# A change to a kernel

A Trainium2 kernel in raw Bass for eight cores. Each change is traced through the code before it is run; then its result is given, and at the end why.

## The inputs

From the reference program:

~~~python
D_MODEL = 1024
BATCH = 32
SEQ = 2048
DEPTH = 1
DEC_BATCH = 32
DEC_SEQ = 16
PAST_LEN = 2048
CHUNK = 64
LRU_WIDTH = D_MODEL // 2
ATTN_WIDTH = D_MODEL - LRU_WIDTH
HEAD_DIM = 64
N_HEADS = ATTN_WIDTH // HEAD_DIM
N_LRU_BLOCKS = 8
LRU_BLOCK = LRU_WIDTH // N_LRU_BLOCKS
CONV_WIDTH = 4
LRU_C = 8.0
LEFT_CHUNKS = 8
BAND = (LEFT_CHUNKS + 1) * CHUNK
MAX_REL = 128
D_FF = ((8 * D_MODEL // 3 + 255) // 256) * 256
IN_COLS = 2 * LRU_WIDTH + 3 * ATTN_WIDTH
EPS = 1e-6
CACHE_ROWS = min(LEFT_CHUNKS * CHUNK, PAST_LEN)
def setup_inputs(seed: int = 0) -> dict:
    key = jax.random.key(seed)
    ks = jax.random.split(key, 24)
    f32 = jnp.float32
    def nrm(k, shape, s):
        return s * jax.random.normal(k, shape, f32)
    u = jax.random.uniform(ks[14], (DEPTH, LRU_WIDTH), f32, 0.9, 0.999)
    s = u ** (1.0 / LRU_C)
    lam = jnp.log(s) - jnp.log1p(-s)
    return {
        'x_prompt': nrm(ks[0], (BATCH, SEQ, D_MODEL), 1.0),
        'x_sample': nrm(ks[1], (DEC_BATCH, DEC_SEQ, D_MODEL), 1.0),
        'state_conv': nrm(ks[2], (DEPTH, DEC_BATCH, CONV_WIDTH - 1, LRU_WIDTH), 1.0),
        'state_lru': nrm(ks[3], (DEPTH, DEC_BATCH, LRU_WIDTH), 0.5),
        'cache_k': nrm(ks[4], (DEPTH, DEC_BATCH, CACHE_ROWS, N_HEADS, HEAD_DIM), 1.0),
        'cache_v': nrm(ks[5], (DEPTH, DEC_BATCH, CACHE_ROWS, N_HEADS, HEAD_DIM), 1.0),
        'norm_mix': 1.0 + nrm(ks[6], (DEPTH, D_MODEL), 0.05),
        'w_in': nrm(ks[7], (DEPTH, D_MODEL, IN_COLS), D_MODEL ** -0.5),
        'conv_w': nrm(ks[8], (DEPTH, CONV_WIDTH, LRU_WIDTH), CONV_WIDTH ** -0.5),
        'conv_b': nrm(ks[9], (DEPTH, LRU_WIDTH), 0.02),
        'lru_wa': nrm(ks[10], (DEPTH, N_LRU_BLOCKS, LRU_BLOCK, LRU_BLOCK), LRU_BLOCK ** -0.5),
        'lru_ba': nrm(ks[11], (DEPTH, LRU_WIDTH), 0.02),
        'lru_wx': nrm(ks[12], (DEPTH, N_LRU_BLOCKS, LRU_BLOCK, LRU_BLOCK), LRU_BLOCK ** -0.5),
        'lru_bx': nrm(ks[13], (DEPTH, LRU_WIDTH), 0.02),
        'lru_lambda': lam,
        'rel_bias': nrm(ks[15], (DEPTH, N_HEADS, 2 * MAX_REL + 1), 0.1),
        'norm_lru_out': 1.0 + nrm(ks[16], (DEPTH, LRU_WIDTH), 0.05),
        'norm_attn_out': 1.0 + nrm(ks[17], (DEPTH, ATTN_WIDTH), 0.05),
        'w_out': nrm(ks[18], (DEPTH, D_MODEL, D_MODEL), D_MODEL ** -0.5),
        'norm_ffn': 1.0 + nrm(ks[19], (DEPTH, D_MODEL), 0.05),
        'w_gate': nrm(ks[20], (DEPTH, D_MODEL, D_FF), D_MODEL ** -0.5),
        'w_up': nrm(ks[21], (DEPTH, D_MODEL, D_FF), D_MODEL ** -0.5),
        'w_down': nrm(ks[22], (DEPTH, D_FF, D_MODEL), D_FF ** -0.5),
        'norm_final': 1.0 + nrm(ks[23], (D_MODEL,), 0.05),
    }
~~~

## The kernel

This version passes the check below. Parts that the changes do not touch are left out, as marked.

~~~python
import numpy as np
from contextlib import ExitStack
import concourse.bass as bass
import concourse.mybir as mybir
from concourse.bass_utils import run_bass_kernel_spmd
F32 = mybir.dt.float32
BF16 = mybir.dt.bfloat16
AF = mybir.ActivationFunctionType
ALU = mybir.AluOpType
D = 1024
LW = 512
DFF = 2816
NF = 22
INC = 2560
EPS = 1e-6
# ... lines 16 to 24 left out
B_DN = list(range(19, 25))
NBLK = 25
NFW = 5
NMW = 5
# ... lines 29 to 35 stand in the diff
    for s in range(NSEQ):
        for t in range(NT):
            tiles.append(dict(kind="p", s=s, t=t, nb=4, nr=128, ntok=512, nseg=1, L=512, last=(t == NT - 1),
                              row0=s * SEQ + t * 512, woff=(t % 2) * 512, vblk=[(4 * t + b) % 8 for b in range(4)]))
    tiles.append(dict(kind="s", s=0, t=0, nb=1, nr=NS * DSEQ, ntok=NS * DSEQ, nseg=NS, L=DSEQ, last=True, row0=0,
# ... lines 41 to 55 left out
def rounds_of(T, NS):
# ... lines 57 to 60 left out
    for i, (m, hg, kb, fst, lst) in enumerate(us):
        if fst or len(out[-1]) == 3:
            out.append([])
        out[-1].append(i)
    return out + [[]]
def plan_of(T, NS):
# ... lines 67 to 89 stand in the diff
                put(25 + 7 * sq + half, "ckx", sq, half)
                put(26 + 7 * sq + half, "ck", sq, half)
            for i in range(4):
                put((28, 30, 31, 32)[i] + 7 * sq, "att", 4 * sq + i)
            put(29 + 7 * sq, "cv", sq, 0)
            put(30 + 7 * sq, "cv", sq, 1)
# ... lines 96 to 123 stand in the diff
    dt = lambda n, s, k="ExternalInput", d=F32: nc.dram_tensor(n, s, d, kind=k).ap()
    xp = dt("x_prompt", [NSEQ * SEQ, D])
    xs = dt("x_sample", [NS * DSEQ, D])
    state_conv = dt("state_conv", [NS, 3, LW])
    state_lru = dt("state_lru", [NS, LW])
# ... lines 129 to 162 left out
    tiles = tiles_of(NSEQ, SEQ, NS, DSEQ)
    J = len(tiles)
    BLK, UN, GRP, KV, LAST = [0], [0], [0], [0], [0]
    for T in tiles:
# ... lines 167 to 173 stand in the diff
    plans = [plan_of(T, NS) for T in tiles]
# ... lines 175 to 181 stand in the diff
        fn[bank] += 1
    def take_m(key, nbank):
# ... lines 184 to 189 stand in the diff
        for s in range(NSLOTS):
            now += 1
            if p >= 2 and s < tiles[p - 2]["nb"]:
                xturn["n3", p - 2, s] = len(xturn)
            if p < J and 5 <= s < 5 + tiles[p]["nb"]:
                xload_at[p, s - 5] = now
# ... lines 196 to 203 left out
                        for b in range(tiles[j]["nb"]):
# ... lines 205 to 209 left out
            for step in mix(p, s):
                nbank = 3 if tiles[p]["kind"] == "p" else 2
# ... lines 212 to 214 left out
                elif kind == "ga":
                    take_m(("ga", p, a[0], 0), nbank)
                    take_m(("ga", p, a[0], 1), nbank)
                elif kind == "att":
                    for i in rounds[p][a[0]]:
                        take_m(("s", p, i), nbank)
                if kind in ("sq1", "sq2"):
                    xturn["t" + kind[2], p, a[0]] = len(xturn)
# ... lines 223 to 240 stand in the diff
    for sq in range(NS):
        for half in range(2):
            order += [(slot0 + (28 + 7 * (sq - 1) + half if sq else 10), 2, half, ("ck", sq, half)),
                      (slot0 + (31 + 7 * (sq - 1) + half if sq else 10), 3, half, ("cv", sq, half))]
    order = [o[3] for o in sorted(order, key=lambda o: o[:3])]
    with ExitStack() as es:
        sb = lambda n, s, d=F32: es.enter_context(nc.sbuf_tensor(n, s, d))
        sem = lambda n: es.enter_context(nc.semaphore(n))
# ... lines 249 to 251 left out
        actT = sb("actT", [128, 8, 512], BF16)
        ffnT = sb("ffnT", [128, 8, 512], BF16)
        hT = sb("hT", [128, NF, 512], BF16)
        tmp = sb("tmp", [128, 2, 4, 512])
        upre = sb("upre", [128, 4, 515])
        gbuf = sb("gbuf", [128, 4, 512])
# ... lines 258 to 260 left out
        ucb = sb("ucb", [128, 2, 512], BF16)
        y2 = sb("y2", [128, 2, 512], BF16)
        pT = sb("pT", [128, 4, 512], BF16)
        ya = sb("ya", [128, 4, 512])
        yab = sb("yab", [128, 2, 512], BF16)
        xsb = sb("xsb", [128, 2, D], BF16)
        biasT = sb("biasT", [128, 3, 8, 128], BF16)
        biasN = sb("biasN", [64, 8, 64], BF16)
        scr = sb("scr", [128, 2, 512])
        gfin = sb("gfin", [128, D])
        gw = sb("gw", [128, 2, 4, 128], BF16)
        ident = sb("ident", [128, 128], BF16)
        ones = sb("ones", [128, 2], BF16)
# ... lines 274 to 279 stand in the diff
        psM = [pp("psM%d" % i) for i in range(3)]
        psO = pp("psO")
        CW = lambda j, c: cst[:, j * 4 + c: j * 4 + c + 1]
# ... lines 283 to 288 left out
        EM05 = cst[:, 40:41]
        EP05 = cst[:, 41:42]
        CBH = cst[:, 48:56]
        with ExitStack() as es1:
# ... lines 293 to 299 left out
            u_misc, u_e0, u_e1, u_e2 = sem("u_misc"), sem("u_e0"), sem("u_e1"), sem("u_e2")
            u_stg, u_wsc = [sem("u_stg0"), sem("u_stg1")], [sem("u_wsc0"), sem("u_wsc1")]
            u_gst, u_mask, u_bn, u_id, u_half, u_lam, u_ext, u_b, u_cvt_act, u_cvt_dve = (
                sem("u_" + n) for n in ("gst", "mask", "bn", "id", "half", "lam", "ext", "b", "cvt_act", "cvt_dve"))
# ... lines 304 to 362 left out
            def _(sp):
# ... lines 364 to 407 left out
            def _(g):
# ... lines 409 to 432 left out
            def _(v):
# ... lines 434 to 453 left out
                for blk in range(NBLK):
# ... lines 455 to 457 left out
                    for k, (iv, ov, gain) in enumerate(views(blk)):
                        if not on_act(parts[blk] + k):
                            if gain is None:
                                v.tensor_copy(out=ov, in_=iv).then_inc(u_cvt_dve, 1)
                            else:
                                v.tensor_scalar(out=ov, in0=iv, scalar1=gain, scalar2=None,
                                                op0=ALU.mult).then_inc(u_cvt_dve, 1)
            @block.scalar
            def _(a):
# ... lines 467 to 470 left out
                for blk in range(NBLK):
# ... lines 472 to 474 left out
                    for k, (iv, ov, gain) in enumerate(views(blk)):
                        if on_act(parts[blk] + k):
                            a.activation(out=ov, in_=iv, func=AF.Copy,
                                         scale=1.0 if gain is None else gain).then_inc(u_cvt_act, 1)
        block = es.enter_context(nc.Block())
        s_f = [sem("f%d" % i) for i in range(NFW)]
        s_m = [sem("m%d" % i) for i in range(NMW)]
        s_x = [sem("x%d" % b) for b in range(4)]
# ... lines 483 to 489 stand in the diff
        m_filled = [sem("m_filled%d" % i) for i in range(3)]
        m_taken = [sem("m_taken%d" % i) for i in range(3)]
        p_pv, p_dn = sem("p_pv"), sem("p_dn")
        a_sq1, a_ucb, a_gsq, a_e1, a_e2, a_tg, a_sqrt, a_sqA, a_sq2, a_tanh, a_sq3, a_cv = (
# ... lines 494 to 509 stand in the diff
        def wait_filled(e, key):
            e.wait_ge(m_filled[mturn[key][0]], mturn[key][1] + 1)
        def wait_taken(e, key):
            e.wait_ge(m_taken[mturn[key][0]], mturn[key][1] + 1)
        def wait_ffilled(e, key):
            e.wait_ge(f_filled[fturn[key][0]], fturn[key][1] + 1)
        def wait_ftaken(e, key):
            e.wait_ge(f_taken[fturn[key][0]], fturn[key][1] + 1)
        def wait_xsb(e, key):
            i = xturn[key] - 2
            if i >= 0:
                old = xorder[i]
                if old[0] == "n3":
                    e.wait_ge(a_sq3, BLK[old[1]] + old[2] + 1)
# ... lines 524 to 526 left out
        def _(pe):
            def free(key):
                if mturn[key][1]:
                    pe.wait_ge(m_taken[mturn[key][0]], mturn[key][1])
                return mturn[key][0]
            def f_free(key):
                if fturn[key][1]:
                    pe.wait_ge(f_taken[fturn[key][0]], fturn[key][1])
# ... lines 535 to 547 left out
            def feed_forward(j, s):
                T = tiles[j]
                nb, nr, TS, ck = T["nb"], T["nr"], slice(0, T["ntok"]), chunk(j, s)
                if ck[0] in "gu":
# ... lines 552 to 557 left out
                    wv = fw[:, fslot[j, "gu", f] % NFW, :].rearrange("p (g k c) -> p g k c", g=2, k=8)
# ... lines 559 to 563 left out
                else:
                    _, half, c = ck
# ... lines 566 to 570 left out
                    wv = w.rearrange("p (k c) -> p k c", c=512)
                    for b in range(nb):
# ... lines 573 to 575 left out
                        for kf in (2 * c, 2 * c + 1):
                            i = pe.matmul(psF[t][0:nr, :], lhsT=hT[:, kf, b * 128:b * 128 + nr], rhs=wv[:, kf % 4, :],
                                          start=(kf == 0), stop=(kf == NF - 1))
                        if c == 10:
                            i.then_inc(f_filled[t], 1)
                        elif b == nb - 1 and c % 2:
# ... lines 582 to 588 stand in the diff
                    m_loaded(p, "in", m // 2)
                wv = mw[:, mslot[p, "in", m // 2] % NMW, :].rearrange("p (a k c) -> p a k c", a=2, k=8)
                t = free(("in", p, m))
                for k in range(8):
                    i = pe.matmul(psM[t][:, TS], lhsT=wv[:, m % 2, k, :], rhs=actT[:, k, TS], start=(k == 0), stop=(k == 7))
                i.then_inc(m_filled[t], 1)
            def rows(p, T, which, b):
# ... lines 596 to 600 left out
                for k in range(8):
                    wv = mw[:, mslot[p, which, k // 4] % NMW, :].rearrange("p (k c) -> p k c", k=4)
# ... lines 603 to 605 left out
            def gates(p, T, c):
                TS = slice(0, T["ntok"])
# ... lines 608 to 621 left out
            def scores(p, T, u):
                m, hg, kb, _, _ = units[p][u]
# ... lines 624 to 642 left out
                                  skip_group_check=True)
                i.then_inc(m_filled[t], 1)
            def values(p, T, u):
# ... lines 646 to 656 stand in the diff
                        pe.wait_ge(a_cv, 4 * m + kb + 1)
                wait_taken(pe, ("s", p, u))
                ov = o[:, 0:260].rearrange("p (h d) -> p h d", h=4)
                for jj in range(4):
                    i = pe.matmul(ov[0:w, jj, :], lhsT=pT[0:nk, (UN[p] + u) % 4, jj * w:(jj + 1) * w],
                                  rhs=vext[0:nk, vb, hg * 4 + jj, 0:65], start=(fst and jj == 0), stop=(lst and jj == 3),
                                  skip_group_check=True)
                i.then_inc(p_pv, 1)
            def attention(p, T, i):
                if i == 0:
# ... lines 667 to 674 stand in the diff
                for u in rounds[p][i]:
                    if T["kind"] == "s" and u % 8 == 0 and u < 8 * NS:
                        for half in range(2):
                            wait_taken(pe, ("ck", p, u // 8, half))
                    scores(p, T, u)
            def y_transposes(p, T, b):
                nr = T["nr"]
                pe.wait_ge(d_yab, BLK[p] + b + 1)
# ... lines 683 to 687 left out
            def out(p, T, b, half):
                nr = T["nr"]
                if b == 0 and half == 0:
                    pe.wait_ge(d_yl, 4 * p + 4)
                    for i in range(4):
                        m_loaded(p, "out", i)
                if half == 0:
                    wait_taken(pe, ("tA", p, b))
# ... lines 696 to 703 stand in the diff
                    if p:
                        feed_forward(p - 1, s)
                    for kind, *a in mix(p, s):
                        T = tiles[p]
                        if kind == "t1":
# ... lines 709 to 728 left out
        def _(a):
            def feed_forward(j, s):
                ck, TS = chunk(j, s), slice(0, tiles[j]["ntok"])
# ... lines 732 to 738 left out
            def square3(j, b):
                nr, q = tiles[j]["nr"], xturn["n3", j, b] % 2
# ... lines 741 to 743 left out
                a.activation(out=xsb[0:nr, q, :], in_=X[0:nr, j % 2, b, :], func=AF.Square,
                             accum_out=st[0:nr, SS3 + b:SS3 + b + 1]).then_inc(a_sq3, 1)
            def square1(p, T, b):
                nr, q = T["nr"], xturn["t1", p, b] % 2
                a.wait_ge(s_x[b], 16 * (p + 1))
                wait_xsb(a, ("t1", p, b))
                a.activation(out=xsb[0:nr, q, :], in_=X[0:nr, p % 2, b, :], func=AF.Square,
                             accum_out=st[0:nr, SS1 + b:SS1 + b + 1]).then_inc(a_sq1, 1)
            def evict(key, dst, n, nr, b):
                if b % 2 == 0:
                    t = bank(key)
                    wait_filled(a, key)
                    a.activation(out=dst[:, :, b * 128:b * 128 + nr], in_=bf8(t)[:, 0:n, 0:nr],
                                 func=AF.Copy).then_inc(m_taken[t], 1)
            def project(p, T, m):
                TS, c, t = slice(0, T["ntok"]), m % 4, bank(("in", p, m))
                wait_filled(a, ("in", p, m))
                if m < 4:
                    if p:
# ... lines 763 to 773 stand in the diff
                    a.activation(out=qT[64:128, 2 * c + 1, TS], in_=psM[t][64:128, TS],
                                 func=AF.Copy).then_inc(m_taken[t], 1)
                else:
                    a.activation(out=kT[:, c, T["woff"]:T["woff"] + T["ntok"]], in_=psM[t][:, TS],
                                 func=AF.Copy).then_inc(m_taken[t], 1)
            def rows(p, T, which, b):
                nr, t = T["nr"], bank((which, p, b))
                wait_filled(a, (which, p, b))
                if which == "v":
                    i = a.activation(out=vext[0:nr, T["vblk"][b], :, 0:64],
                                     in_=psM[t][0:nr, :].rearrange("p (h d) -> p h d", h=8), func=AF.Copy)
# ... lines 785 to 798 stand in the diff
                if c >= 2:
                    wait_filled(a, ("ga", p, c - 2, 1))
                a.activation(out=ucb[:, c % 2, TS], in_=V(T, c, 4), func=AF.Copy).then_inc(a_ucb, 1)
            def gelu_square(p, T, c):
                TS = slice(0, T["ntok"])
# ... lines 804 to 811 stand in the diff
                a.activation(out=V(T, c, 1), in_=V(T, c, 1), func=AF.Tanh).then_inc(a_tg, 1)
            def gates(p, T, c):
                TS = slice(0, T["ntok"])
                tr, ti = bank(("ga", p, c, 0)), bank(("ga", p, c, 1))
                wait_filled(a, ("ga", p, c, 0))
                a.wait_ge(d_gl, 4 * p + c + 1)
                a.activation(out=V(T, c, 1), in_=psM[tr][:, TS], func=AF.Tanh, bias=HBA(c),
                             scale=0.5).then_inc(m_taken[tr], 1)
                wait_filled(a, ("ga", p, c, 1))
                if 4 * p + c - 1 > 0:
                    a.wait_ge(d_scan, 4 * p + c - 1)
                a.activation(out=V(T, c, 2), in_=psM[ti][:, TS], func=AF.Tanh, bias=HBX(c),
                             scale=0.5).then_inc(m_taken[ti], 1)
                wait_taken(a, ("ga", p, c, 0))
# ... lines 826 to 828 left out
            def root(p, T, c):
# ... lines 830 to 873 left out
                wait_xsb(a, ("t2", p, b))
# ... lines 875 to 878 left out
                    if p >= 2 and s < tiles[p - 2]["nb"]:
# ... lines 880 to 920 left out
        def _(v):
            def feed_forward(j, s):
                T, ck, TS = tiles[j], chunk(j, s), slice(0, tiles[j]["ntok"])
# ... lines 924 to 934 left out
                elif ck[0] == "d" and ck[2] == 10:
                    half = ck[1]
                    for b in range(nb):
# ... lines 938 to 940 left out
                        v.tensor_tensor(out=xh, in0=psF[t][0:nr, :], in1=xh, op=ALU.add).then_inc(f_taken[t], 1)
            def final(j, b):
                nr = tiles[j]["nr"]
                v.wait_ge(g_r3, BLK[j] + b + 1)
                v.scalar_tensor_tensor(out=X[0:nr, j % 2, b, :], in0=X[0:nr, j % 2, b, :], scalar=st[0:nr, R3 + b:R3 + b + 1],
                                       in1=gfin[0:nr, :], op0=ALU.mult, op1=ALU.mult).then_inc(d_y, 1)
            def scale(key, rcol, ready, at, done, par, nr, b):
                v.wait_ge(ready, at)
                v.tensor_scalar(out=xsb[0:nr, xturn[key] % 2, :], in0=X[0:nr, par, b, :],
                                scalar1=st[0:nr, rcol + b:rcol + b + 1], scalar2=None, op0=ALU.mult).then_inc(done, 1)
            def evict(key, dst, n, nr, b):
                if b % 2:
                    t = bank(key)
                    wait_filled(v, key)
                    v.tensor_copy(out=dst[:, :, b * 128:b * 128 + nr], in_=bf8(t)[:, 0:n, 0:nr]).then_inc(m_taken[t], 1)
            def conv(p, T, c):
                L = T["L"]
                V4 = seg(T, V(T, c, 4))
                wait_taken(v, ("in", p, c))
                if T["kind"] == "s":
                    v.wait_ge(s_state, 16 * (4 * NS + 4))
# ... lines 962 to 974 stand in the diff
                for i, k in enumerate((2, 1, 0)):
                    v.wait_ge(d_cv, n + i + 1)
                    v.scalar_tensor_tensor(out=V4, in0=uv(T, c)[:, :, k:k + L], scalar=CW(k, c), in1=V4, op0=ALU.mult,
                                           op1=ALU.add).then_inc(d_cv, 1)
            def gelu(p, T, c):
                TS = slice(0, T["ntok"])
                v.wait_ge(a_tg, 4 * p + c + 1)
                v.scalar_tensor_tensor(out=gbuf[:, c, TS], in0=V(T, c, 1), scalar=1.0, in1=gbuf[:, c, TS], op0=ALU.add,
                                       op1=ALU.mult).then_inc(d_gl, 1)
            def gate(p, T, c):
                wait_taken(v, ("ga", p, c, 1))
                v.wait_ge(d_cv, 16 * p + 4 * c + 4)
                v.scalar_tensor_tensor(out=V(T, c, 2), in0=V(T, c, 2), scalar=1.0, in1=V(T, c, 4), op0=ALU.add,
                                       op1=ALU.mult).then_inc(d_iu, 1)
            def scan(p, T, c):
                TS = slice(0, T["ntok"])
                V1, V2, V3, V4 = (V(T, c, k) for k in (1, 2, 3, 4))
                v.wait_ge(a_sqrt, 4 * p + c + 1)
                v.wait_ge(d_iu, 4 * p + c + 1)
                v.tensor_tensor(out=V2, in0=V2, in1=V1, op=ALU.mult).then_inc(d_b, 1)
                v.wait_ge(d_b, 4 * p + c + 1)
                if p:
                    v.wait_ge(g_hp, 4 * (p - 1) + c + 1)
                for sg in range(T["nseg"]):
                    i = v.tensor_tensor_scan(out=seg(T, V4)[:, sg, :], data0=seg(T, V3)[:, sg, :],
                                             data1=seg(T, V2)[:, sg, :], initial=hprev[:, c, sg:sg + 1], op0=ALU.mult,
# ... lines 1001 to 1009 stand in the diff
                wait_filled(v, ("ssl", p, pr))
                if pr == 0:
                    v.tensor_scalar(out=st[0:nr, SL0:SL0 + nb], in0=psM[t][0:nr, 0:nb], scalar1=1.0 / LW, scalar2=EPS,
                                    op0=ALU.mult, op1=ALU.add).then_inc(m_taken[t], 1)
                else:
                    wait_taken(v, ("ssl", p, 0))
                    v.scalar_tensor_tensor(out=st[0:nr, TLC:TLC + nb], in0=psM[t][0:nr, 0:nb], scalar=1.0 / LW,
                                           in1=st[0:nr, SL0:SL0 + nb], op0=ALU.mult, op1=ALU.add).then_inc(m_taken[t], 1)
            def finish(p, T, u):
                m, hg, kb, _, lst = units[p][u]
                if not lst:
                    return
                nq, o, g = (128, psO, GRP[p] + 2 * m + hg) if T["kind"] == "p" else (64, (psO, psM[2])[hg], GRP[p] + hg)
                b = m if T["kind"] == "p" else 0
                ov = o[0:nq, 0:260].rearrange("p (h d) -> p h d", h=4)
                r = st[0:nq, RS + hg * 4:RS + hg * 4 + 4]
# ... lines 1026 to 1037 stand in the diff
                                scalar2=None, op0=ALU.mult).then_inc(d_yab, 1)
            def residual(p, T, b, half):
                nr, t = T["nr"], bank(("o", p, b, half))
                xh = X[0:nr, p % 2, b, half * 512:(half + 1) * 512]
                wait_filled(v, ("o", p, b, half))
                v.scalar_tensor_tensor(out=xh, in0=psM[t][0:nr, :], scalar=st[0:nr, RL + b:RL + b + 1], in1=xh,
                                       op0=ALU.mult, op1=ALU.add).then_inc(m_taken[t], 1)
# ... lines 1045 to 1053 left out
                    if p >= 2 and 1 <= s <= tiles[p - 2]["nb"]:
# ... lines 1055 to 1087 left out
        def _(g):
            def rsqrt(nr, ss, tc, rc, ready, at, mid, done):
                g.wait_ge(ready, at)
                g.tensor_scalar(out=st[0:nr, tc:tc + 1], in0=st[0:nr, ss:ss + 1], scalar1=1.0 / D, scalar2=EPS, op0=ALU.mult,
                                op1=ALU.add).then_inc(mid, 1)
                g.wait_ge(mid, at)
                g.tensor_tensor(out=st[0:nr, rc:rc + 1], in0=st[0:nr, tc:tc + 1], in1=EM05[0:nr, :], op=ALU.pow).then_inc(done, 1)
            def store(j, b):
                T = tiles[j]
                nr, r0 = T["nr"], T["row0"] + b * 128
                g.wait_ge(d_y, BLK[j] + b + 1)
                g.dma_start(out=(y_prompt if T["kind"] == "p" else y_sample)[r0:r0 + nr, :],
                            in_=X[0:nr, j % 2, b, :]).then_inc(s_y[b], 16)
            def history(p, T, c):
                if T["last"]:
                    wait_taken(g, ("in", p, c))
                    if T["kind"] == "s":
                        g.wait_ge(s_state, 16 * (4 * NS + 4))
                    for sg in range(T["nseg"]):
                        dst = (prompt_conv[T["s"]] if T["kind"] == "p" else sample_conv[sg])[:, c * 128:(c + 1) * 128]
                        g.dma_start(out=dst.rearrange("j p -> p j"), in_=uv(T, c)[:, sg, T["L"]:T["L"] + 3],
                                    **NCD).then_inc(s_conv[c], 16)
                if T["kind"] == "p":
                    g.wait_ge(d_cv, 16 * p + 4 * c + 4)
                    if T["last"]:
                        g.memset(upre[:, c, 0:3], 0.0).then_inc(g_hist, 1)
                    else:
# ... lines 1115 to 1127 stand in the diff
                g.tensor_scalar(out=V1, in0=V1, scalar1=C1, scalar2=C0, op0=ALU.mult, op1=ALU.add).then_inc(g_g1, 1)
                g.wait_ge(g_g1, 4 * p + c + 1)
                g.tensor_tensor(out=V1, in0=V1, in1=gbuf[:, c, 0:T["ntok"]], op=ALU.mult).then_inc(g_g2, 1)
            def after_scan(p, T, c):
                TS, nseg, L = slice(0, T["ntok"]), T["nseg"], T["L"]
# ... lines 1133 to 1141 stand in the diff
                    g.tensor_copy(out=hprev[:, c, 0:1], in_=V4[:, T["ntok"] - 1:T["ntok"]]).then_inc(g_hp, 1)
                g.wait_ge(d_yl, 4 * p + c + 1)
                if c >= 2:
# ... lines 1145 to 1151 stand in the diff
                g.tensor_tensor(out=st[0:nr, RL:RL + nb], in0=st[0:nr, TLC:TLC + nb],
# ... lines 1153 to 1170 stand in the diff
                g.memset(pT[:, U % 4, 0:256], 0.0).then_inc(g_z, 1)
            for p in range(J + 2):
                for s in range(NSLOTS):
                    if p >= 2 and s < tiles[p - 2]["nb"]:
                        n = BLK[p - 2] + s + 1
                        rsqrt(tiles[p - 2]["nr"], SS3 + s, T3C + s, R3 + s, a_sq3, n, g_t3, g_r3)
                    if p >= 2 and 1 <= s <= tiles[p - 2]["nb"]:
                        store(p - 2, s - 1)
                    for kind, *x in mix(p, s):
# ... lines 1180 to 1190 left out
                        elif kind == "rl":
                            lru_scale(p, T)
                        elif kind == "att" and T["kind"] == "s":
                            for u in rounds[p][x[0]]:
# ... lines 1195 to 1201 stand in the diff
            for b in range(4):
# ... lines 1203 to 1209 stand in the diff
                if what == "f":
                    (j, kind, *at), _, _ = f_loads[x[0]]
                    if x[0] >= NFW:
                        last = f_loads[x[0] - NFW][1]
                        if isinstance(last, int):
                            sp.wait_ge(p_dn, last)
                        else:
                            wait_ffilled(sp, last)
# ... lines 1218 to 1220 left out
                    else:
                        half, i = at
                        w = 2048 if i < 5 else 1024
                        src = wsc[B_DN[i]][:, half * w:(half + 1) * w]
# ... lines 1225 to 1231 stand in the diff
                    src = wsc[blk][:, (i % 2) * 2048:(i % 2 + 1) * 2048]
                    sp.dma_start(out=mw[:, x[0] % NMW, :], in_=src).then_inc(s_m[x[0] % NMW], 16)
                elif what == "x":
                    p, b = x
                    T = tiles[p]
                    if p >= 2:
                        sp.wait_ge(s_y[b], 16 * (p - 1))
                    r0 = T["row0"] + b * 128
# ... lines 1240 to 1245 stand in the diff
                        sp.wait_ge(g_hp, 4 * (J - 1))
                        for sg in range(NS):
                            sp.dma_start(out=upre[:, c, sg * 19:sg * 19 + 3],
                                         in_=state_conv[sg][:, c * 128:(c + 1) * 128].rearrange("j p -> p j"),
                                         **NCD).then_inc(s_state, 16)
                        sp.dma_start(out=hprev[:, c, 0:NS], in_=state_lru[:, c * 128:(c + 1) * 128].rearrange("s p -> p s"),
                                     **NCD).then_inc(s_state, 16)
                elif what == "ck":
# ... lines 1254 to 1256 left out
                    elif J >= 3:
                        sp.wait_ge(s_y[1 + half], 16 * (J - 2))
                    sp.dma_start(out=cstK(half), in_=cache_k[sq][half * 256:(half + 1) * 256, :].rearrange("(c p) f -> p c f", p=128)
                                 ).then_inc(s_ck[half], 16)
                elif what == "cv":
# ... lines 1262 to 1264 left out
                    elif half == 0 and J >= 3:
                        sp.wait_ge(s_y[3], 16 * (J - 2))
                    elif half == 1:
                        sp.wait_ge(d_yab, BLK[J - 1])
# ... lines 1269 to 1272 left out
def kernel(**inputs):
    NC = 8
    B, SEQ, _ = inputs["x_prompt"].shape
    DB, DSEQ, _ = inputs["x_sample"].shape
    NSEQ = B // NC
    NS = DB // NC
    key = (NSEQ, SEQ, NS, DSEQ)
    if key not in _CACHE:
# ... lines 1281 to 1312 left out
~~~

## The check

Each version is built for the chip and then run in the instruction-level simulator with its race detector on. The run must end, and the outputs must be finite and agree with the reference within bounds. A version can fail by a data race, a semaphore race, a deadlock, NaN or inf, wrong values, a read of memory that it has not written, or a refusal by the build. The simulator fills memory that was never written with NaN and refuses most reads of bytes that still belong to an earlier tile.

## Change 1, to the kernel above

~~~diff
--- before.py
+++ after.py
@@ -29,7 +29,8 @@
 NSLOTS = 66
 SS1, R1, SS2, R2, SS3, R3, SSA, SL0, RL, SCA = (0, 4, 8, 12, 16, 20, 24, 28, 32, 36)
 T1C, T2C, T3C, TAC, TLC, RS, SQL = (40, 44, 48, 52, 56, 60, 68)
-IN_ORDER = [8, 9, 10, 11, 12, 13, 14, 15, 0, 1, 4, 5, 2, 3, 6, 7]
+IN_ORDER = {"p": [0, 1, 4, 5, 2, 3, 6, 7, 8, 9, 10, 11, 12, 13, 14, 15],
+            "s": [8, 9, 10, 11, 12, 13, 14, 15, 0, 1, 4, 5, 2, 3, 6, 7]}
 def tiles_of(NSEQ, SEQ, NS, DSEQ):
     NT = SEQ // 512
     tiles = []
@@ -67,23 +68,22 @@
     plan = [[] for _ in range(NSLOTS)]
     def put(s, *step):
         plan[s].append(step)
+    prompt = T["kind"] == "p"
     for b in range(T["nb"]):
-        put(10 + b, "sq1", b)
-        put(11 + b, "xs1", b)
-        put(12 + b, "t1", b)
-    for i, m in enumerate(IN_ORDER[:8]):
-        put(16 + i, "in", m)
+        put(11 + b, "sq1", b)
+        put(12 + b, "xs1", b)
+        put(14 + b, "t1", b)
+    for i, m in enumerate(IN_ORDER[T["kind"]]):
+        put(18 + i if prompt else 16 + i + 4 * (i >= 8), "in", m)
     for b in range(T["nb"]):
-        put(24 + b, "v", b)
+        put(34 + b if prompt else 24, "v", b)
         if T["last"]:
-            put(24 + b, "k", b)
-    for i, m in enumerate(IN_ORDER[8:]):
-        put(28 + i, "in", m)
-    if T["kind"] == "p":
+            put(19 + b if prompt else 24, "k", b)
+    if prompt:
         for i in range(len(rounds_of(T, NS))):
-            put(28 + i, "att", i)
+            put(34 + i, "att", i)
         for m in range(4):
-            put(45 if m == 3 else 33 + 4 * m, "sqA", m)
+            put(39 + 4 * m, "sqA", m)
     else:
         for sq in range(NS):
             for half in range(2):
@@ -96,28 +96,29 @@
         put(54, "att", 4 * NS)
         put(55, "att", 4 * NS + 1)
         put(56, "sqA", 0)
+    l = 0 if prompt else 10
     for pr in range(2):
         for q in range(2):
             c = 2 * pr + q
-            put((29, 39)[pr] + q, "conv", c)
-            put((30, 40)[pr] + q, "ucb", c)
-            put((31, 38)[pr] + q, "gelA", c)
-            put((33, 40)[pr] + q, "gelB", c)
-            put((34, 41)[pr] + q, "ga", c)
-            put((36, 43)[pr], "root", c)
-            put((37, 44)[pr] + q, "scan", c)
-        put((40, 47)[pr], "ssl", pr)
-    put(47, "rl")
-    s = 48 if T["kind"] == "p" else 56
-    put(s, "sca")
+            put(l + (19, 29)[pr] + q, "conv", c)
+            put(l + (21, 31)[pr] + q, "ucb", c)
+            put(l + (21, 28)[pr] + q, "gelA", c)
+            put(l + (23, 30)[pr] + q, "gelB", c)
+            put(l + (24, 32)[pr] + q, "ga", c)
+            put(l + (26, 34)[pr], "root", c)
+            put(l + (27, 35)[pr] + q, "scan", c)
+        put(l + (31, 39)[pr], "ssl", pr)
+    put(l + 39, "rl")
     for b in range(T["nb"]):
-        put(s + 1 + b, "yab", b)
-        put(s + 2 + b, "tA", b)
-        put(s + 3 + b, "o", b, 0)
-        put(s + 3 + b, "o", b, 1)
-        put(s + 4 + b, "sq2", b)
-        put(s + 6 + b, "xs2", b)
-        put(s + 7 + b, "t2", b)
+        s = 39 + 4 * b if prompt else 56
+        put(s, "sca", b)
+        put(s + 1, "yab", b)
+        put(s + 2, "tA", b)
+        put(s + 3, "o", b, 0)
+        put(s + 4 if prompt else s + 3, "o", b, 1)
+        put(s + 5, "sq2", b)
+        put(s + 7, "xs2", b)
+        put(s + 8, "t2", b)
     return plan
 def build(NSEQ, SEQ, NS, DSEQ=16):
     nc = bass.Bass("TRN2", target_bir_lowering=False)
@@ -167,7 +168,7 @@
         BLK.append(BLK[-1] + T["nb"])
         UN.append(UN[-1] + len(units_of(T, NS)))
         GRP.append(GRP[-1] + (8 if T["kind"] == "p" else 2))
-        KV.append(KV[-1] + (2 * T["nb"] if T["last"] else 0))
+        KV.append(KV[-1] + (T["nb"] if T["last"] else 0))
         LAST.append(LAST[-1] + T["last"])
     units = [units_of(T, NS) for T in tiles]
     rounds = [rounds_of(T, NS) for T in tiles]
@@ -175,7 +176,7 @@
     mix = lambda p, s: plans[p][s] if p < J else []
     def chunk(j, s):
         return ("gu"[s % 2], s // 2) if s < 2 * NF else ("d", (s - 2 * NF) // 11, (s - 2 * NF) % 11)
-    fturn, mturn, xturn, fn, mn, mlast = {}, {}, {}, [0] * 4, [0] * 3, 0
+    fturn, mturn, mpos, xturn, fn, mn, mlast = {}, {}, {}, {}, [0] * 4, [0] * 3, 0
     f_loads, m_loads, now = [], [], 0
     def take_f(key, bank):
         fturn[key] = (bank, fn[bank])
@@ -184,6 +185,7 @@
         nonlocal mlast
         mlast = (mlast + 1) % nbank
         mturn[key] = (mlast, mn[mlast])
+        mpos[key] = now
         mn[mlast] += 1
     xload_at = {}
     for p in range(J + 2):
@@ -223,18 +225,18 @@
                 if kind == "ckx":
                     xturn["ck", p, a[0], a[1]] = len(xturn)
                 if kind == "in" and a[0] % 2 == 0:
-                    m_loads.append([(p, "in", a[0] // 2), ("in", p, a[0] + 1), now + 1])
+                    m_loads.append([(p, "in", a[0] // 2), ("in", p, a[0] + 1)])
                 if kind in ("v", "k") and a[0] == 0:
                     for half in range(2):
-                        m_loads.append([(p, kind, half), (kind, p, tiles[p]["nb"] - 1), now + tiles[p]["nb"] - 1])
+                        m_loads.append([(p, kind, half), (kind, p, tiles[p]["nb"] - 1)])
                 if kind == "o" and a == (0, 0):
                     for half in range(4):
-                        m_loads.append([(p, "out", half), ("o", p, tiles[p]["nb"] - 1, 1), now + tiles[p]["nb"] - 1])
+                        m_loads.append([(p, "out", half), ("o", p, tiles[p]["nb"] - 1, 1)])
     xorder = list(xturn)
     fslot = {l[0]: i for i, l in enumerate(f_loads)}
     mslot = {l[0]: i for i, l in enumerate(m_loads)}
     order = [(f_loads[i - NFW][2] if i >= NFW else 0, 1, i, ("f", i)) for i in range(len(f_loads))]
-    order += [(m_loads[i - NMW][2] if i >= NMW else 0, 0, i, ("m", i)) for i in range(len(m_loads))]
+    order += [(mpos[m_loads[i - NMW][1]] if i >= NMW else 0, 0, i, ("m", i)) for i in range(len(m_loads))]
     order += [(xload_at[p, b] if p >= 1 else 0, -1, b, ("x", p, b)) for p, b in xload_at]
     slot0 = xload_at[J - 1, 0] - 5
     order += [(slot0 + 5, -2, 0, ("state",))]
@@ -274,6 +276,7 @@
         cst = sb("cst", [128, 64])
         st = sb("st", [128, 96])
         hprev = sb("hprev", [128, 4, 4])
+        hlast = sb("hlast", [128, 4, 4])
         gains = sb("gains", [128, 3, 8])
         pp = lambda n: es.enter_context(nc.psum_tensor(n, [128, 512], F32))
         psF = [pp("psF%d" % i) for i in range(4)]
@@ -483,7 +486,7 @@
         s_y = [sem("y%d" % b) for b in range(4)]
         s_conv = [sem("conv%d" % c) for c in range(4)]
         s_lru = [sem("lru%d" % c) for c in range(4)]
-        s_kv, s_state = sem("kv"), sem("state")
+        s_k, s_v, s_state = sem("k"), sem("v"), sem("state")
         s_ck, s_cv = [sem("ck%d" % h) for h in range(2)], [sem("cv%d" % h) for h in range(2)]
         f_filled = [sem("f_filled%d" % i) for i in range(4)]
         f_taken = [sem("f_taken%d" % i) for i in range(4)]
@@ -494,16 +497,20 @@
             sem("a_" + n) for n in ("sq1", "ucb", "gsq", "e1", "e2", "tg", "sqrt", "sqA", "sq2", "tanh", "sq3", "cv"))
         d_xs1, d_cv, d_iu, d_gl, d_b, d_scan, d_yl, d_rc, d_fin, d_ssl, d_yab, d_xs2, d_y, d_ck = (
             sem("d_" + n) for n in ("xs1", "conv", "iu", "gl", "b", "scan", "yl", "rc", "fin", "ssl", "yab", "xs2", "y", "ck"))
-        g_t1, g_r1, g_hist, g_g1, g_g2, g_hp, g_y2, g_rl, g_sql, g_ta, g_sa, g_sca, g_t2, g_r2, g_t3, g_r3, g_z = (
+        g_t1, g_r1, g_hist, g_g1, g_g2, g_hp, g_y2, g_rl, g_sql, g_ta, g_sa, g_sca, g_t2, g_r2, g_t3, g_r3, g_z, g_hl = (
             sem("g_" + n) for n in ("t1", "r1", "hist", "g1", "g2", "hp", "y2", "rl", "sql", "ta", "sa", "sca", "t2",
-                                    "r2", "t3", "r3", "z"))
+                                    "r2", "t3", "r3", "z", "hl"))
         uv = lambda T, c: upre[:, c, 0:T["nseg"] * (3 + T["L"])].rearrange("p (s l) -> p s l", s=T["nseg"])
         seg = lambda T, V: V.rearrange("p (s l) -> p s l", s=T["nseg"])
         bf8 = lambda bank: psM[bank][:].bitcast(BF16).rearrange("p (k c) -> p k c", k=8)
         bank = lambda key: mturn[key][0]
         fbank = lambda key: fturn[key][0]
         V = lambda T, c, k: tmp[:, c % 2, k - 1, 0:T["ntok"]]
-        kvst = lambda which, b, nr: tmp[0:nr, 1 if which == "k" else 0, b, :]
+        yv = lambda c: gbuf[:, c, :].bitcast(BF16)[:, 0:512]
+        def kvst(T, which, b):
+            if which == "k":
+                return ya[0:T["nr"], b, :]
+            return upre[0:T["nr"], b, 3:515] if T["kind"] == "p" else ya[0:T["nr"], 3, :]
         xpar = (J - 1) % 2
         cstK = lambda half: X[:, xpar, 1 + half, :].rearrange("p (c f) -> p c f", c=2)
         cstV = lambda half: X[:, xpar, 3, :].rearrange("p (c f) -> p c f", c=2) if half == 0 else ya[:, 1:3, :]
@@ -582,7 +589,7 @@
                             i.then_inc(p_dn, 1)
             def project(p, T, m):
                 TS = slice(0, T["ntok"])
-                if m == IN_ORDER[0]:
+                if m == (8 if T["kind"] == "s" else 0):
                     for b in range(T["nb"]):
                         wait_taken(pe, ("t1", p, b))
                 if m % 2 == 0:
@@ -646,11 +653,14 @@
                 m, hg, kb, fst, lst = units[p][u]
                 if T["kind"] == "p":
                     nk, w, vb, o = 128, 128, (4 * T["t"] + m - 4 + kb) % 8, psO
-                    if fst and GRP[p] + 2 * m + hg:
-                        pe.wait_ge(d_fin, GRP[p] + 2 * m + hg)
+                    if fst:
+                        wait_taken(pe, ("v", p, m))
+                        if GRP[p] + 2 * m + hg:
+                            pe.wait_ge(d_fin, GRP[p] + 2 * m + hg)
                 else:
                     nk, w, vb, o = 128 if m < NS else 64, 64, kb, (psO, psM[2])[hg]
                     if fst:
+                        wait_taken(pe, ("v", p, 0))
                         pe.wait_ge(d_fin, GRP[p])
                         pe.wait_ge(m_taken[2], mn[2])
                     if m < NS:
@@ -667,8 +677,6 @@
                     for c in range(4):
                         wait_taken(pe, ("in", p, 8 + c))
                         wait_taken(pe, ("in", p, 12 + c))
-                    for b in range(T["nb"]):
-                        wait_taken(pe, ("v", p, b))
                 if i:
                     for u in rounds[p][i - 1]:
                         values(p, T, u)
@@ -696,8 +704,10 @@
                 t = free(("o", p, b, half))
                 for k in range(8):
                     wv = mw[:, mslot[p, "out", k // 2] % NMW, :].rearrange("p (k c) -> p k c", k=2)
-                    i = pe.matmul(psM[t][0:nr, :], lhsT=actT[:, k, b * 128:b * 128 + nr],
-                                  rhs=wv[:, k % 2, half * 512:(half + 1) * 512], start=(k == 0), stop=(k == 7))
+                    yT = yv(k) if k < 4 else actT[:, k, :]
+                    i = pe.matmul(psM[t][0:nr, :], lhsT=yT[:, b * 128:b * 128 + nr],
+                                  rhs=wv[:, k % 2, half * 512:(half + 1) * 512],
+                                  start=(k == 0), stop=(k == 7))
                 i.then_inc(m_filled[t], 1)
             for p in range(J + 1):
                 for s in range(NSLOTS):
@@ -763,11 +773,12 @@
                         a.wait_ge(g_hist, 4 * (p - 1) + c + 1)
                     if LAST[p]:
                         a.wait_ge(s_conv[c], 16 * LAST[p])
+                        a.wait_ge(s_v, 16 * KV[p])
                     a.activation(out=uv(T, c)[:, :, 3:3 + T["L"]], in_=seg(T, psM[t][:, TS]),
                                  func=AF.Copy).then_inc(m_taken[t], 1)
                 elif m < 8:
                     if p:
-                        a.wait_ge(d_yl, 4 * (p - 1) + c + 1)
+                        wait_filled(a, ("o", p - 1, tiles[p - 1]["nb"] - 1, 1))
                     a.activation(out=gbuf[:, c, TS], in_=psM[t][:, TS], func=AF.Copy).then_inc(m_taken[t], 1)
                 elif m < 12:
                     a.activation(out=qT[0:64, 2 * c, TS], in_=psM[t][0:64, TS], func=AF.Copy)
@@ -785,14 +796,12 @@
                     if not T["last"]:
                         i.then_inc(m_taken[t], 1)
                 if T["last"]:
-                    if which == "v" and b == 0 and p:
-                        a.wait_ge(d_yl, 4 * p)
-                        a.wait_ge(g_hp, 4 * p)
-                        if LAST[p]:
-                            for c in range(4):
-                                a.wait_ge(s_lru[c], 16 * LAST[p])
-                            a.wait_ge(s_kv, 16 * KV[p])
-                    a.activation(out=kvst(which, b, nr), in_=psM[t][0:nr, :], func=AF.Copy).then_inc(m_taken[t], 1)
+                    if which == "k" or T["kind"] == "s":
+                        a.wait_ge(d_yab, BLK[p])
+                    else:
+                        a.wait_ge(d_cv, 16 * p + 16)
+                        a.wait_ge(s_conv[b], 16 * (LAST[p] + T["nseg"]))
+                    a.activation(out=kvst(T, which, b), in_=psM[t][0:nr, :], func=AF.Copy).then_inc(m_taken[t], 1)
             def conv_copy(p, T, c):
                 TS = slice(0, T["ntok"])
                 a.wait_ge(d_cv, 16 * p + 4 * c + 4)
@@ -804,8 +813,6 @@
                 wait_taken(a, ("in", p, 4 + c))
                 if 4 * p + c - 1 > 0:
                     a.wait_ge(d_b, 4 * p + c - 1)
-                if T["last"] and c < 2:
-                    a.wait_ge(s_kv, 16 * KV[p + 1])
                 a.activation(out=V(T, c, 1), in_=gbuf[:, c, TS], func=AF.Square).then_inc(a_gsq, 1)
             def gelu_tanh(p, T, c):
                 a.wait_ge(g_g2, 4 * p + c + 1)
@@ -962,13 +969,6 @@
                 if 4 * p + c - 1 > 0:
                     v.wait_ge(d_yl, 4 * p + c - 1)
                     v.wait_ge(g_hp, 4 * p + c - 1)
-                if c < 2:
-                    if LAST[p]:
-                        v.wait_ge(s_lru[c + 2], 16 * LAST[p])
-                    if T["last"]:
-                        v.wait_ge(s_kv, 16 * KV[p + 1])
-                elif T["last"]:
-                    v.wait_ge(s_lru[c - 2], 16 * (LAST[p] + T["nseg"]))
                 n = 16 * p + 4 * c
                 v.tensor_scalar(out=V4, in0=uv(T, c)[:, :, 3:3 + L], scalar1=CW(3, c), scalar2=CB(c), op0=ALU.mult,
                                 op1=ALU.add).then_inc(d_cv, 1)
@@ -1001,9 +1001,7 @@
                                              op1=ALU.add)
                 i.then_inc(d_scan, 1)
                 v.wait_ge(d_scan, 4 * p + c + 1)
-                if c == 0:
-                    wait_filled(v, ("in", p, IN_ORDER[-1]))
-                v.scalar_tensor_tensor(out=actT[:, c, TS], in0=gbuf[:, c, TS], scalar=0.5, in1=V4, op0=ALU.mult,
+                v.scalar_tensor_tensor(out=yv(c)[:, TS], in0=gbuf[:, c, TS], scalar=0.5, in1=V4, op0=ALU.mult,
                                        op1=ALU.mult).then_inc(d_yl, 1)
             def sum_squares(p, T, pr):
                 nb, nr, t = T["nb"], T["nr"], bank(("ssl", p, pr))
@@ -1026,12 +1024,14 @@
                 v.wait_ge(p_pv, UN[p] + u + 1)
                 v.reciprocal(out=r, in_=ov[:, :, 64]).then_inc(d_rc, 1)
                 v.wait_ge(d_rc, g + 1)
+                if T["last"]:
+                    v.wait_ge(s_k, 16 * KV[p + 1])
                 v.tensor_tensor(out=ya[0:nq, b, hg * 256:(hg + 1) * 256].rearrange("p (h d) -> p h d", h=4),
                                 in0=ov[:, :, 0:64], in1=r.unsqueeze(2).to_broadcast([nq, 4, 64]),
                                 op=ALU.mult).then_inc(d_fin, 1)
             def scale_y(p, T, b):
                 nr = T["nr"]
-                v.wait_ge(g_sca, p + 1)
+                v.wait_ge(g_sca, BLK[p] + b + 1)
                 if b >= 2:
                     wait_filled(v, ("tA", p, b - 2))
                 v.tensor_scalar(out=yab[0:nr, b % 2, :], in0=ya[0:nr, b, :], scalar1=st[0:nr, SCA + b:SCA + b + 1],
@@ -1115,13 +1115,12 @@
                         g.tensor_copy(out=upre[:, c, 0:3], in_=upre[:, c, 512:515]).then_inc(g_hist, 1)
             def rows(p, T, which, b):
                 if T["last"]:
-                    nr = T["nr"]
                     wait_taken(g, (which, p, b))
                     if T["kind"] == "p":
                         dst = (prompt_v if which == "v" else prompt_k)[T["s"]][b * 128:(b + 1) * 128, :]
                     else:
                         dst = (sample_v if which == "v" else sample_k)[:, :]
-                    g.dma_start(out=dst, in_=kvst(which, b, nr)).then_inc(s_kv, 16)
+                    g.dma_start(out=dst, in_=kvst(T, which, b)).then_inc(s_k if which == "k" else s_v, 16)
             def gelu_poly(p, T, c):
                 V1 = V(T, c, 1)
                 g.wait_ge(a_gsq, 4 * p + c + 1)
@@ -1133,9 +1132,13 @@
                 V4 = V(T, c, 4)
                 g.wait_ge(d_scan, 4 * p + c + 1)
                 if T["last"]:
+                    if LAST[p]:
+                        g.wait_ge(s_lru[c], 16 * LAST[p])
+                    g.tensor_copy(out=hlast[:, c, 0:nseg], in_=seg(T, V4)[:, :, L - 1]).then_inc(g_hl, 1)
+                    g.wait_ge(g_hl, 4 * LAST[p] + c + 1)
                     for sg in range(nseg):
                         dst = (prompt_lru[T["s"]] if T["kind"] == "p" else sample_lru[sg])[c * 128:(c + 1) * 128]
-                        g.dma_start(out=dst.rearrange("(p o) -> p o", o=1), in_=seg(T, V4)[:, sg, L - 1:L],
+                        g.dma_start(out=dst.rearrange("(p o) -> p o", o=1), in_=hlast[:, c, sg:sg + 1],
                                     **NCD).then_inc(s_lru[c], 16)
                     g.memset(hprev[:, c, 0:1], 0.0).then_inc(g_hp, 1)
                 else:
@@ -1145,7 +1148,7 @@
                     wait_filled(g, ("ssl", p, 0))
                 elif p:
                     wait_filled(g, ("ssl", p - 1, 1))
-                g.tensor_tensor(out=y2[:, c % 2, TS], in0=actT[:, c, TS], in1=actT[:, c, TS], op=ALU.mult).then_inc(g_y2, 1)
+                g.tensor_tensor(out=y2[:, c % 2, TS], in0=yv(c)[:, TS], in1=yv(c)[:, TS], op=ALU.mult).then_inc(g_y2, 1)
             def lru_scale(p, T):
                 nb, nr = T["nb"], T["nr"]
                 wait_taken(g, ("ssl", p, 1))
@@ -1153,18 +1156,18 @@
                                 in1=EM05[0:nr, :].to_broadcast([nr, nb]), op=ALU.pow).then_inc(g_rl, 1)
                 g.tensor_tensor(out=st[0:nr, SQL:SQL + nb], in0=st[0:nr, TLC:TLC + nb],
                                 in1=EP05[0:nr, :].to_broadcast([nr, nb]), op=ALU.pow).then_inc(g_sql, 1)
-            def attention_scale(p, T):
-                nb, nr = T["nb"], T["nr"]
-                g.wait_ge(a_sqA, BLK[p] + nb)
-                g.tensor_scalar(out=st[0:nr, TAC:TAC + nb], in0=st[0:nr, SSA:SSA + nb], scalar1=1.0 / LW, scalar2=EPS,
-                                op0=ALU.mult, op1=ALU.add).then_inc(g_ta, 1)
-                g.wait_ge(g_ta, p + 1)
-                g.tensor_tensor(out=st[0:nr, SCA:SCA + nb], in0=st[0:nr, TAC:TAC + nb],
-                                in1=EM05[0:nr, :].to_broadcast([nr, nb]), op=ALU.pow).then_inc(g_sa, 1)
-                g.wait_ge(g_sa, p + 1)
+            def attention_scale(p, T, b):
+                nr, n = T["nr"], BLK[p] + b + 1
+                g.wait_ge(a_sqA, n)
+                g.tensor_scalar(out=st[0:nr, TAC + b:TAC + b + 1], in0=st[0:nr, SSA + b:SSA + b + 1], scalar1=1.0 / LW,
+                                scalar2=EPS, op0=ALU.mult, op1=ALU.add).then_inc(g_ta, 1)
+                g.wait_ge(g_ta, n)
+                g.tensor_tensor(out=st[0:nr, SCA + b:SCA + b + 1], in0=st[0:nr, TAC + b:TAC + b + 1], in1=EM05[0:nr, :],
+                                op=ALU.pow).then_inc(g_sa, 1)
+                g.wait_ge(g_sa, n)
                 g.wait_ge(g_sql, p + 1)
-                g.tensor_tensor(out=st[0:nr, SCA:SCA + nb], in0=st[0:nr, SCA:SCA + nb], in1=st[0:nr, SQL:SQL + nb],
-                                op=ALU.mult).then_inc(g_sca, 1)
+                g.tensor_tensor(out=st[0:nr, SCA + b:SCA + b + 1], in0=st[0:nr, SCA + b:SCA + b + 1],
+                                in1=st[0:nr, SQL + b:SQL + b + 1], op=ALU.mult).then_inc(g_sca, 1)
             def clear(p, u):
                 U = UN[p] + u
                 g.wait_ge(p_pv, U - 3)
@@ -1195,7 +1198,7 @@
                                 if units[p][u][0] < NS:
                                     clear(p, u)
                         elif kind == "sca":
-                            attention_scale(p, T)
+                            attention_scale(p, T, x[0])
                         elif kind == "sq2":
                             rsqrt(T["nr"], SS2 + x[0], T2C + x[0], R2 + x[0], a_sq2, BLK[p] + x[0] + 1, g_t2, g_r2)
             n_p = LAST[J - 1]
@@ -1203,7 +1206,8 @@
                 g.wait_ge(s_y[b], 16 * (J if b == 0 else J - 1))
                 g.wait_ge(s_conv[b], 16 * (n_p + NS))
                 g.wait_ge(s_lru[b], 16 * (n_p + NS))
-            g.wait_ge(s_kv, 16 * KV[J])
+            g.wait_ge(s_k, 16 * KV[J])
+            g.wait_ge(s_v, 16 * KV[J])
         @block.sync
         def _(sp):
             for what, *x in order:
@@ -1225,7 +1229,7 @@
                     w = src.shape[1]
                     sp.dma_start(out=fw[:, x[0] % NFW, 0:w], in_=src).then_inc(s_f[x[0] % NFW], 16)
                 elif what == "m":
-                    (p, kind, i), _, _ = m_loads[x[0]]
+                    (p, kind, i), _ = m_loads[x[0]]
                     if x[0] >= NMW:
                         wait_filled(sp, m_loads[x[0] - NMW][1])
                     blk = {"in": B_IN[i // 2], "v": B_INV, "k": B_INK, "out": B_OUT[i // 2 % 2]}[kind]
@@ -1240,6 +1244,7 @@
                     sp.dma_start(out=X[0:T["nr"], p % 2, b, :], in_=(xp if T["kind"] == "p" else xs)[r0:r0 + T["nr"], :]
                                  ).then_inc(s_x[b], 16)
                 elif what == "state":
+                    sp.wait_ge(s_v, 16 * KV[J - 1])
                     for c in range(4):
                         sp.wait_ge(g_hist, 4 * (J - 1))
                         sp.wait_ge(s_conv[c], 16 * LAST[J - 1])
~~~

### Trace

1. The diff, in order.
- `IN_ORDER` becomes a dict per tile kind; prompt tiles project 0..7 before q and k.
- `plan_of`: new slots for sq1/xs1/t1, in, v, k, att, sqA and the LRU steps; `sca` per block; o half 1 one slot later.
- `KV` counts one DMA per block; `mpos` records slots and replaces the third field of `m_loads`.
- New SBUF `hlast`; `s_kv` splits into `s_k`, `s_v`; new `g_hl`.
- `yv(c)`: bf16 view of the first half of `gbuf[:, c]`, replacing `actT[:, 0:4]` for the LRU output; `kvst` moves from `tmp` to `ya` (k) and `upre` or `ya` (v).
- PE: first-projection test, waits for v moved into `values`, `out` reads `yv`.
- ACT: waits for `upre`, `gbuf` and the staging.
- DVE: waits on `s_lru`/`s_kv` removed, scan writes `yv`, finish waits `s_k`, `scale_y` waits per block.
- Pool: `hlast` copy, `y2` from `yv`, per-block attention scale.
- SP: weight order and the state wait.

2. Front of a prompt tile. sq1 runs at 11..14, xs1 at 12..15, t1 at 14..17; `xsb` has two buffers. Does sq1(2) at slot 13 hang, since `wait_xsb` looks back two turns to t1(0), which PE issues at slot 14? PE's t1(0) needs xs1(0) from DVE slot 12, which needs sq1(0) from ACT slot 11; neither needs ACT past 13. sq1(3) at 14 likewise looks to t1(1) at PE slot 15, fed by xs1(1) at DVE 13. PE's feed-forward at 14 and 15 uses one of four psF banks per slot, so its reuse points to slots 10 and 11. The chain has no cycle through printed lines.

3. Weights. For a prompt tile that is not last, the loads are in 0..7 (needed 18, 20, ..., 32), v 8..9 (34), out 10..13 (42). Load 10 reuses load 5, last used at 29; load 13 reuses load 8, released at 37; the next tile's first five are released at 37 or 55. A last tile inserts k: in0, k0, k1, in2, in1, in3, in4... The releases are 19, 22, 22, 21, 23, so the sort on `mpos` puts load 8 before 6 and 7. Does that mix semaphores? Each load uses `s_m[x[0] % NMW]` and its own `mw` slot: 8, 6 and 7 are slots 3, 1 and 2. Needs (26, 28, 30) lie after the releases. In the sample tile v1 reuses in's first pair (17) and out reuses 24, 29, 31, 33 before 59. This closes.

4. `out` reads `yv(k)` for k below 4. DVE writes it with `in0=gbuf[:, c, TS]`, fp32, and `out=yv(c)[:, TS]`, bf16, in one instruction. Does the write overtake the read? Element i is written at byte 2i and read at byte 4i, so writes trail reads. The hazard that the Trainium skill's VectorE page gives for overlap is the 2-port modes, which need a single source; this instruction has two tensor inputs. The bitcast gives 1024 bf16 columns, of which 512 are used; bf16 in SBUF is legal for Pool, PE and DVE.

5. Reuse of `gbuf`. The next tile's copy waits `wait_filled(a, ("o", p - 1, ..., 1))`. Is Pool's read for `y2` covered? PE's ssl for pair 1 (slot 39) consumes `y2` before out (42); the wait on it stands in left-out lines that the diff does not alter. The removed `IN_ORDER[-1]` wait guarded a write of `actT` by scan, which no longer occurs; tA evictions follow a filled bank whose transposes come after all projections and v rows in PE order. The TensorE page says MATMULs start and complete in program order.

6. LRU slots. c=0: conv 19, ucb 21, gelA 21, gelB 23, ga 24, root 26, scan 27; in 0 and in 4 are at 18 and 20. c=2: conv 29 waits `d_yl` and `g_hp` at 4p+1, given by scan 0 at 27. gelA 2 at 28 waits `d_b` at 4p+1, also from scan 0. c=3: gelA 29 and conv 30 wait on scan 1 at 28. ga 2 at 32 waits `d_scan` at 4p+1. `after_scan` for c=2 (35) waits ssl 0 (31), which needs y2 of c=0,1 only. No forward dependency.

7. `tmp` and `hlast`. Removed waits protected DMAs reading `tmp`. The lru DMA now reads `hlast`, copied under `g_hl`, then `g.wait_ge(g_hl, 4 * LAST[p] + c + 1)`: first last tile 1..4, second 5..8, matching four increments per last tile. The memset raising `g_hp` comes after that wait, so conv's wait on `g_hp` covers the read of V4. Reuse waits `s_lru[c]` at 16*LAST[p]; each prompt last tile adds one DMA per c. The copy's shapes are [128, nseg] on both sides.

8. k staging in `ya`. ACT waits `d_yab` at BLK[p], so all earlier blocks are scaled, and sqA preceded each through `a_sqA`, `g_sca`. finish overwrites `ya` after `s_k` at 16*KV[p+1]; four per prompt last tile, one for the sample. SP's cv half 1 into `ya[:, 1:3]` waits `d_yab` at BLK[J-1], itself after finish. Sample k is block 0 and v block 3, disjoint from 1:3.

9. v staging in `upre[0:128, b, 3:515]`. Readers are conv (`d_cv` 16p+16; conv 3 is at 30, v at 34) and the conv DMA (`s_conv[b]` at 16*(LAST[p]+1)). Pool's memset touches columns 0:3 only. The next tile's in 0..3 waits `s_v` at 16*KV[p].

10. Can the sample's v DMA satisfy that `s_v` wait in place of a late prompt DMA? The sample's v is at 24, before in 0 at 28, and ACT there waits for the filled bank and `d_yab`, not for `s_v`. But SP's `("state",)` entry has key slot0+5, −2, and waits `s_v` at 16*KV[J-1]; the sample's x load sorts behind it at −1. x feeds sq1, t1 and the v rows, so the v DMA is issued after the wait has passed. The count is unambiguous.

11. Attention. att i is at 34+i. Assuming five key blocks per group (unit lines are left out), rounds are 3+2, 17 with the empty one: slots 34..50. Block m=0 ends at 38, sqA at 39; m=3 ends at 50, sqA at 51. `values` waits v m at `fst`; diagonal block kb=4 is vblk of m, and smaller m were waited for earlier on PE. With fewer blocks at t=0, m=1 starts values near 37 and v 1 is at 35. Rewriting vext and kT follows filled banks behind the previous tile's PE reads.

12. Per-block scale. `sca` 0 at 39 stands behind sqA, ssl and `rl` in plan order, so Pool has issued the `g_sql` increment it waits on. `g_sca`, `g_ta`, `g_sa` gain one per block; each waits BLK[p]+b+1. Block 3: 51, 52, 53, 54, 55, 56, 58, t2 at 59, under 66. t2 0 at 47 overwrites `ffnT` after gate/up chunks end at 43.

13. No fault follows from the printed lines. The riskiest new access is the sample's v DMA counting on `s_v`, closed by `sp.wait_ge(s_v, 16 * KV[J - 1])` ahead of the sample's x load; next is the in-place `yv` write. Left-out bodies (root, sqA, y_transposes) remain a residual risk. The forecast is a pass.

Verdict before the run: it passes the check (chance of passing: 80 in 100).

### Result

The version passed the check. It also gave the right result on a Trainium2 chip.

## Why change 1 passed

A near version failed with a data race:

~~~text
RaceCondition: Single-core race (core 0)
WRITE(upre) without proper synchronization with prior op READ(upre) that updates v to 208, but this WRITE only waited on v >= 192. Both are SDMA packets (numbered per (queue, engine) ring, over the whole run, in the order their producers registered them): prior is packets on SWDGE queue 0 (qPoolDynamic) engines 0,1,2,3,4,5,6,7,8,9,10,11,12,13,14,15 (#139 on engine 0); current is packets on HWDGE queue of SP (qSPDynamicHW) engines 0,1,2,3,4,5,6,7,8,9,10,11,12,13,14,15 (#891 on engine 0): different DMA queues, and nothing but a waited semaphore orders packets across queues. Remedy: wait the earl [cut]
[cut]
~~~

From that version to this one:

~~~diff
--- before.py
+++ after.py
@@ -1245,4 +1245,5 @@
                                  ).then_inc(s_x[b], 16)
                 elif what == "state":
+                    sp.wait_ge(s_v, 16 * KV[J - 1])
                     for c in range(4):
                         sp.wait_ge(g_hist, 4 * (J - 1))
~~~

The most fragile place is the reuse of `upre`. For a last prompt tile, `kvst` now stages v in `upre[0:T["nr"], b, 3:515]`, and a Pool DMA that raises `s_v` by 16 reads it. The SP state loads write `upre[:, c, sg * 19:sg * 19 + 3]`, so for sg of 1 to 3 they land inside that range. The other SP waits, on `g_hist`, `s_conv[c]` and `g_hp`, say nothing of the last prompt tile's v stores. `sp.wait_ge(s_v, 16 * KV[J - 1])` does.

With four sequences and four blocks each, that wait is 256. The near version lacks only this line, and its message fits: the prior read of `upre` on `qPoolDynamic` raises v to 208, the thirteenth store, likely block 0 of the fourth sequence. The write on `qSPDynamicHW` had waited only for 192. That is 16*KV[p] of the fourth last tile, which ACT waits for before refilling `upre`, and it likely reaches SP through `g_hist`.

The deciding rule is in the message: only a waited semaphore orders packets across DMA queues. The Trainium skill's DMA page agrees. In the kernel before the change v was staged in `tmp`, so this pair did not exist. The near version on a chip: not run.

The trace in hindsight. The forecast was right. Step 10 quoted the deciding line, but only for the count: whether the sample's v store could stand in for a prompt store. The overwrite that the line prevents was never named. Step 9 listed the conv readers, the memset and the next tile's in 0..3, and left out the SP state loads.

One step is partly false. Step 3 has "8, 6 and 7 are slots 3, 1 and 2". The first last tile starts at load 3 * 14 = 42, so these are loads 50, 48 and 49, in slots 0, 3 and 4. They stay distinct, so its conclusion holds.

Step 2's bank reuse, step 5's ssl wait and step 11's rounds rested on left-out lines. The pass settles those doubts for the simulator, and the chip run gave the right result.

To carry over. When a staging buffer moves into memory that another DMA queue later fills, list every later writer of those bytes, one-off loads included, and find for each what orders it after the store, such as a wait on the store's own semaphore at its full count, its own or, as for SP's cv load behind `d_yab`, another engine's.
